# A change to a kernel

A Trainium2 kernel in raw Bass. Each change is traced through the code before it is run; then its result is given, and at the end why.

## The inputs

From the reference program:

~~~python
D_MODEL = 1024
BATCH = 1
SEQ = 512
DEPTH = 1
HEAD_DIM = 64
N_HEADS_A = 8
N_KV_A = 2
N_HEADS_B = 8
N_KV_B = 2
WIDTH_A = N_HEADS_A * HEAD_DIM
WIDTH_B = N_HEADS_B * HEAD_DIM
MIX_WIDTH = WIDTH_A + WIDTH_B
Q_BLOCK = 128
WINDOW = 128
GRID_W = 64
ROPE_THETA = 10000.0
EPS = 1e-6
D_FF = ((8 * D_MODEL + 3 * 256 - 1) // (3 * 256)) * 256
IN_COLS = (N_HEADS_A + 2 * N_KV_A + N_HEADS_B + 2 * N_KV_B) * HEAD_DIM
SPLITS = tuple(int(s) for s in np.cumsum([WIDTH_A, N_KV_A * HEAD_DIM, N_KV_A * HEAD_DIM,
                                           WIDTH_B, N_KV_B * HEAD_DIM])[:])
CHUNK = 64
MIX_WIDTH_2 = D_MODEL
ATTN_WIDTH = MIX_WIDTH_2 // 2
N_HEADS = 8
HEAD_DIM_2 = ATTN_WIDTH // N_HEADS
POOL_WIDTH = MIX_WIDTH_2 - ATTN_WIDTH
POOL_WINDOWS = (2, 4, 8, 16)
N_POOL_GROUPS = len(POOL_WINDOWS)
POOL_GROUP = POOL_WIDTH // N_POOL_GROUPS
IN_WIDTH = 3 * ATTN_WIDTH + N_HEADS + POOL_WIDTH
D_FF_2 = -(-(8 * D_MODEL) // (3 * 256)) * 256
def setup_inputs(seed=0):
    out = dict(first_inputs(seed))
    for name, value in second_inputs(seed + 1).items():
        if name != "x":
            out[name + "_2"] = value
    return out
def setup_inputs(seed=0):
    import zlib
    import numpy as np
    out = dict(_drawn_inputs(seed))
    spreads = {}
    factors = {'sink_b': 8.0}
    for name, (base, spread) in spreads.items():
        noise = np.random.default_rng([zlib.crc32(name.encode()), seed]).standard_normal(out[name].shape)
        drawn = base * np.exp(spread * noise) if base else spread * noise
        out[name] = __import__('jax').numpy.asarray(drawn.astype(out[name].dtype))
    for name, factor in factors.items():
        out[name] = (out[name] * factor).astype(out[name].dtype)
    return out
~~~

## The kernel

This version passes the check below. Parts that the changes do not touch are left out, as marked.

~~~python
from contextlib import ExitStack
import numpy as np
import concourse.bass as bass
from concourse import mybir
F32 = mybir.dt.float32
F32R = mybir.dt.float32r
BF16 = mybir.dt.bfloat16
ACT = mybir.ActivationFunctionType
ALU = mybir.AluOpType
P = 128
S = 512
D = 1024
# ... lines 13 to 18 left out
EPS = 1e-6
# ... lines 20 to 65 left out
STEPS = 4 * len(HEADS1)
# ... lines 67 to 122 left out
SUM_A = STEPS + TURN1 - 1
# ... lines 124 to 130 left out
RING_USES = [("sum", 0)]
for _t in range(TICK0, TICKS):
    RING_USES += [("middle", m) for m in MIDDLE if MIDDLE[m] == _t and m < 4]
    RING_USES += [("turn", _t - TURN1)] if 0 <= _t - TURN1 < STEPS else []
    RING_USES += [("sum", 1)] if _t == SUM_A else []
# ... lines 136 to 141 left out
def build(nc, x_in, w_in, wpool_in, cols_in, mats_in, rope_in, out):
    ctx = ExitStack()
    with ctx:
# ... lines 145 to 168 left out
        acc = place("acc", [P, S])
# ... lines 170 to 249 left out
        class Norm:
            def __init__(self, name, squared=True, added=True, summed=True):
# ... lines 252 to 255 left out
                if summed:
                    self.summed = sem(name + "_summed")
                    self.ready = sem(name + "_ready")
# ... lines 259 to 263 left out
        n_ga = Norm("n_groupA", squared=False)
        n_mp, n_fo = (Norm(n, summed=False) for n in ("n_mix", "n_down1"))
        n_in2, n_f2 = (Norm(n) for n in ("n_in2", "n_ffn2"))
        n_fin = Norm("n_final", summed=False)
# ... lines 268 to 304 left out
        class InPhase:
# ... lines 306 to 338 left out
            def low_count(self, m):
                return sum({"q": 2, "k": 2}.get(self.tiles[f][1], 1) for f in self.fins[:self.fin_count(m)])
# ... lines 341 to 365 left out
        def first_group(pe, c0, t0, h, order):
# ... lines 367 to 370 left out
            for k, j in order:
# ... lines 372 to 380 left out
                seen_j.add(j)
# ... lines 382 to 387 left out
        def sum_squares(pe, norm, n_added, source, bank, last=None):
# ... lines 389 to 393 left out
            ins.then_inc(norm.summed, 1)
        def down_last(name, half):
            return (banks[(TILE0[name] + KT - 1) % 4], banks[4])[half]
        def down_sum_begin(pe, full, half, bank):
            n = HALVES[half]
            pe.wait_ge(full.added, KT - 1)
            pe.matmul(bank[:, n], ones[:, :], acc[:, n], start=True, stop=False)
        def down_sum(pe, full, halves, half, bank):
# ... lines 402 to 405 left out
            pe.matmul(bank[:, n], ones[:, :], sw[:, (KT - 1) % 2, n], start=False, stop=True).then_inc(halves[half].summed, 1)
# ... lines 407 to 410 left out
        def pe_in(pe, ph):
# ... lines 412 to 419 left out
            for m in range(n + 4):
# ... lines 421 to 426 left out
                for what in ph.aux_at[m]:
                    kind, tile = what
                    a = ph.aux_index(what)
                    if a >= 2:
                        k2, t2 = ph.aux_order[a - 2]
                        if k2 == "sumsq":
                            pe.wait_ge(ph.norm.ready, 1)
# ... lines 434 to 438 left out
                    if kind == "sumsq":
                        pe.wait_ge(ph.norm.added, KT - 1)
                        pe.matmul(bank[:, :], ones[:, :], acc[:, :], start=True, stop=True).then_inc(ph.norm.summed, 1)
# ... lines 442 to 459 left out
        def vec_in(v, ph):
            n = len(ph.tiles)
            finished = 0
            for m in range(n + 5):
                if finished:
                    v.wait_ge(ph.fin.low, finished)
                if m < n:
# ... lines 467 to 471 left out
                    if m == 0:
                        v.wait_ge(ph.norm.ready, 1)
# ... lines 474 to 477 left out
                    v.tensor_tensor(tile_in(m)[rows, :], in_bank(ph, m)[rows, :], rstd[rows, :], ALU.mult)\
# ... lines 479 to 487 left out
                if 0 <= m - 4 < n and ph.tiles[m - 4][0] == "pool":
                    g = ph.tiles[m - 4][2]
                    v.wait_ge(ph.mix.high, g + 1)
                    v.scalar_tensor_tensor(ml[:, 4 + g, :], ph.aux_bank(("pool", m - 4))[:, :], col("pool_scale", g),
                                           mh[:, 4 + g, :].bitcast(F32), ALU.mult, ALU.subtract).then_inc(ph.mix.low, 1)
        def vec_work(v, ph, m):
            kind, what, i = ph.tiles[m]
            r = m % 2
            if kind == "pool":
# ... lines 497 to 503 left out
                while step < w:
# ... lines 505 to 507 left out
                    link(v, "v", v.tensor_tensor(o[:, step:S], src[:, step:S], src[:, 0:S - step], ALU.add))
                    src, step, turn = o, 2 * step, 1 - turn
                v.tensor_tensor(acc[:, 0:w], src[:, 0:w], cols[:, COLS["inv_count"]:COLS["inv_count"] + w], ALU.mult)\
                    .then_inc(v_link, 1)
                links["v"] += 1
                link(v, "v", v.scalar_tensor_tensor(tb[:, r, w:S], src[:, w:S], 1.0 / w, own[:, w:S], ALU.mult, ALU.subtract))
                v.tensor_tensor(tb[:, r, 0:w], acc[:, 0:w], own[:, 0:w], ALU.subtract).then_inc(ph.worked, 1)
            elif kind == "forget":
                v.wait_ge(bank_read, ph.t0 + m + 1)
                z, l, c = tile_in(m)[0:8, :], sw[0:8, r, :], tb[0:8, r, :]
                link(v, "v", v.tensor_scalar(z, z, col("b_forget", 0, slice(0, 8)), None, ALU.add))
                v.scalar_tensor_tensor(l, z, -1.0, z, ALU.mult, ALU.max).then_inc(ph.log, 1)
                v.wait_ge(ph.log, 3)
                link(v, "v", v.tensor_scalar(z, z, 0.0, None, ALU.min))
                link(v, "v", v.tensor_tensor_scan(c, z, l, 0.0, ALU.add, ALU.subtract))
                v.tensor_scalar(c, c, -1.0 / SCALE, None, ALU.mult).then_inc(ph.worked, 1)
# ... lines 524 to 604 left out
        def act_rstd(act, norm, bank, dst, count):
            act.wait_ge(norm.summed, 1)
            link(act, "a", act.activation(dst[:, :], bank[:, :], ACT.Ln, bias=col("eps"), scale=1.0 / count))
            act.activation(dst[:, :], dst[:, :], ACT.Exp, scale=-0.5).then_inc(norm.ready, 1)
# ... lines 609 to 652 left out
        def middle_bank(m):
            return ring_bank("middle", m) if m < 4 else bank1(m)
# ... lines 655 to 666 left out
        def ring_bank(what, x):
            return banks[4 + RING_USES.index((what, x)) % 2]
        def ring_free(pe, what, x):
            n = RING_USES.index((what, x))
            if n >= 2:
                last, y = RING_USES[n - 2]
                if last == "sum":
                    pe.wait_ge((n_x, n_ga)[y].ready, 1)
# ... lines 675 to 678 left out
        def pe_start(pe):
# ... lines 680 to 686 left out
            sum_squares(pe, n_x, KT, acc, ring_bank("sum", 0))
            for j in range(3):
                products(pe, bank1(j), j, [6, 7], hh, hl, 6, False, True).then_inc(used, 1)
        def pe_tick(pe, t):
# ... lines 691 to 711 left out
            if t == SUM_A:
                ring_free(pe, "sum", 1)
                sum_squares(pe, n_ga, 4, acc, ring_bank("sum", 1))
# ... lines 715 to 778 left out
        def pe_turn1(pe, n):
# ... lines 780 to 783 left out
            bank = ring_bank("turn", n)
# ... lines 785 to 801 left out
        def pe_out1(pe):
# ... lines 803 to 805 left out
            pe.wait_ge(n_ga.ready, 2)
# ... lines 807 to 814 left out
            pe.matmul(banks[6][:, :], ones[:, :], rh[:, :], start=False, stop=True).then_inc(n_gb.summed, 1)
            for d in range(3):
                out_piece(pe, d, 7).then_inc(used, 1)
            for u in range(3, len(UNITS)):
# ... lines 819 to 821 left out
                if u == 3:
                    pe.wait_ge(n_gb.ready, 1)
# ... lines 824 to 826 left out
                    if UNITS[u] == (5, 1) and k == 6:
                        half_sum(pe, 0, banks[6])
                    ins = out_piece(pe, u, k)
                ins.then_inc(first_half if half == 0 else used, 1)
        def half_sum(pe, half, bank):
            n = HALVES[half]
            pe.wait_ge(bank_read, TILE0["out1"] + UNITS.index((KT - 1, half)) + 1)
            pe.wait_ge(n_mh[half].added, 2)
            pe.matmul(bank[:, n], ones[:, :], acc[:, n], start=True, stop=False)
            pe.wait_ge(n_mh[half].squared, 3)
            pe.matmul(bank[:, n], ones[:, :], sw[:, (KT - 1) % 2, n], start=False, stop=True).then_inc(n_mh[half].summed, 1)
        def pe_halves(pe, c0, t0, h, half, order):
            n = HALVES[half]
            seen_k = -1
            for k, j in order:
                slot, bank = (c0 + j) % RING, banks[(t0 + j) % 4]
                first, last = (half, k) == (0, 0), (half, k) == (1, KT - 1)
                if first:
                    slot_wait(pe, c0 + j)
                if k > seen_k:
                    pe.wait_ge(h.low, KT * half + k + 1)
                    seen_k = k
                pe.matmul(bank[:, n], wh[:, slot, k, :], hh[:, k, n], start=first, stop=False, skip_group_check=True)
                pe.matmul(bank[:, n], wh[:, slot, k, :], hl[:, k, n], start=False, stop=False, skip_group_check=True)
                ins = pe.matmul(bank[:, n], wl[:, slot, k, :], hh[:, k, n], start=False, stop=last, skip_group_check=True)
                if last:
                    ins.then_inc(used, 1)
        def pe_gu1_first(pe):
            c0, t0 = CHUNK0["gu1"], TILE0["gu1"]
            pe.wait_ge(bank_read, t0 - 1)
            pe_halves(pe, c0, t0, h_ffn1, 0, [(k, j) for k in range(2) for j in range(2)] + [(k, 2) for k in range(2)]
                      + [(k, j) for k in (2, 3) for j in range(3)])
            half_sum(pe, 1, banks[7])
            pe_halves(pe, c0, t0, h_ffn1, 0, [(k, j) for k in (4, 5, 6) for j in range(3)] + [(k, 3) for k in range(7)]
                      + [(7, j) for j in range(4)])
            pe_halves(pe, c0, t0, h_ffn1, 1, [(k, j) for k in range(SPLIT) for j in range(4)]
                      + [(k, j) for j in range(4) for k in range(SPLIT, KT)])
        def vec_tick(v, t):
            if 0 <= t < STEPS:
                kind, qt, par, kt, vt, aux = HEADS1[t // 4]
                j, s = t % 4, t // 4
                lo, hi = key_range(kind, j)
                v.wait_ge(at1.scores, t + 1)
                if j == 0 and s >= PR1:
                    v.wait_ge(at1.turned, 4 * (s - PR1) + 4)
                v.tensor_scalar(pr1[:, s % PR1, j, lo * P:hi * P], banks[2 + t % 2][:, lo * P:hi * P], -SCALE,
                                negsink[:, aux:aux + 1] if kind == "window" else None,
                                ALU.mult, ALU.min, accum_out=negm[:, t % 8:t % 8 + 1]).then_inc(at1.maxed, 1)
            for m in V_TILES:
                if t == LOW[m, 0]:
                    vec_part1(v, m, 0)
            if 0 <= t - TURN1 < STEPS:
                n = t - TURN1
                q0, q1_ = query_range(HEADS1[n // 4][0], n % 4)
                v.wait_ge(at1.pt.high, n + 1)
                v.tensor_tensor(ptl[:, n % PT, q0 * P:q1_ * P], ring_bank("turn", n)[:, q0 * P:q1_ * P],
                                pth[:, n % PT, q0 * P:q1_ * P].bitcast(F32), ALU.subtract).then_inc(at1.pt.low, 1)
            if t % 4 == 1 and 4 < t <= STEPS + 1:
                s = t // 4 - 1
                c = slice(4 * s % 8, 4 * s % 8 + 4)
                v.wait_ge(at1.exped, 4 * s + 4)
                if s >= 2:
                    v.wait_ge(at1.normed, 4 * s - 4)
                if HEADS1[s][0] == "window":
                    v.wait_ge(at1.sinks, window_heads(s))
                    link(v, "v", v.tensor_tensor(rsum[:, c], rsum[:, c], esink[:, c], ALU.add))
                v.reciprocal(rden[:, c], rsum[:, c]).then_inc(at1.inverted, 1)
            for m in EARLY1:
                if t == DONE[m]:
                    vec_rotate(v, m)
            for m in ROPED:
                for par in range(2):
                    if t == LOW[m, par]:
                        vec_part1(v, m, par)
            for m in ROPED:
                if t == END[m] + 1:
                    vec_project1(v, m)
            for m in EARLY1:
                if t == COS[m]:
                    vec_cosine(v, m)
# ... lines 907 to 912 stand in the diff
                v.wait_ge(at1.lower, s + 1)
                v.tensor_tensor(o, banks[6 + s % 2][0:HD, :], o, ALU.add).then_inc(at1.added, 1)
            for m in range(len(IN1)):
                if t == SPLIT_LOW[m]:
                    vec_split(v, m + RING)
            for i in MIX:
                if t == MIX[i] + 1:
                    vec_mix_low(v, i)
        def window_heads(s):
            return len([h for h in HEADS1[:s + 1] if h[0] == "window"])
        def out1_of(s):
            kind, qt, par = HEADS1[s][0:3]
            return xres[HD * par:HD * par + HD, qt, :]
        def vec_project1(v, m):
            v.wait_ge(used, m + 1)
            if m == 0:
                v.wait_ge(n_x.ready, 1)
            if m in ROPED:
                dst, p = ta[:, slot1(m), :], before1(m)
                if p is not None:
                    v.wait_ge(f1.swapped[slot1(p)], 64 * (ROPED.index(p) // 2 + 1))
                    if p in EARLY1:
                        v.wait_ge(cosined0, EARLY1.index(p) + 1)
                    else:
                        v.wait_ge(f1.cosined, cosine_count(p))
                    if p in NORMED:
                        v.wait_ge(f1.squared, NORMED.index(p) + 1)
            else:
                dst = sq[:, :]
                if V_TILES.index(m):
                    v.wait_ge(f1.middle, middle_count(V_TILES[0]))
            v.tensor_tensor(dst, bank1(m)[:, :], rstd[:, :], ALU.mult).then_inc(bank_read, 1)
        def angles1(m):
            a, n = (krope, 0) if m == 0 else (rope, 0 if m in NORMED else 2)
            return a[:, n, :], a[:, n + 1, :]
        def vec_cosine(v, m):
            r = slot1(m)
            v.wait_ge(gained, 4)
            v.wait_ge(bank_read, m + 1)
            v.tensor_tensor(tb[:, r, :], ta[:, r, :], angles1(m)[0], ALU.mult).then_inc(cosined0, 1)
        def vec_rotate(v, m):
            r, n = slot1(m), EARLY1.index(m)
            v.wait_ge(f1.swapped[r], 64)
            link(v, "v", v.tensor_tensor(sw[:, r, :], sw[:, r, :], angles1(m)[1], ALU.mult))
            v.wait_ge(cosined0, n + 1)
            link(v, "v", v.tensor_tensor(tb[:, r, :], tb[:, r, :], sw[:, r, :], ALU.add))
            v.wait_ge(f1.factor, n + 1)
            v.tensor_tensor(tb[:, r, :], tb[:, r, :], hsq[:, n % 2, :], ALU.mult).then_inc(f1.early, 1)
        def vec_part1(v, m, par):
            what, i = IN1[m][1:]
            v.wait_ge(f1.part.high, PARTED.index((m, par)) + 1)
            if what == "v":
                v.tensor_tensor(v1[:, i, :, :, 1, :], middle_bank(m)[:, :].rearrange("p (b h d) -> p b h d", b=QB, h=2),
                                v1[:, i, :, :, 0, :].bitcast(F32), ALU.subtract).then_inc(f1.part.low, 1)
                return
            src = tb[:, slot1(m), :]
            _, own, other = list(pair())[par]
            if what == "q":
                q = q1[:, Q_ORDER.index(i) % 4, par, :]
                v.tensor_tensor(q[other], src[own], q[own].bitcast(F32), ALU.subtract).then_inc(f1.part.low, 1)
            else:
                v.tensor_tensor(kl1[i][own, par, :], src[own], kh1[i][own, par, :].bitcast(F32), ALU.subtract)\
                    .then_inc(f1.part.low, 1)
        def act_tick(act, t):
            for m in NORMED:
                if t == FACTOR[m]:
                    idx = NORMED.index(m)
                    act.wait_ge(f1.middle, middle_count(m))
                    act.activation(hsq[:, idx % 2, :], middle_bank(m)[:, :], ACT.Ln, bias=col("eps"))\
                        .then_inc(f1.logged, 1)
                    act.wait_ge(f1.logged, idx + 1)
                    act.activation(hsq[:, idx % 2, :], hsq[:, idx % 2, :], ACT.Exp, scale=-0.5).then_inc(f1.factor, 1)
            for m in V_TILES:
                if t == HIGH[m, 0]:
                    act_part1(act, m, 0)
            if 0 <= t - TURN1 < STEPS:
                n = t - TURN1
                q0, q1_ = query_range(HEADS1[n // 4][0], n % 4)
                act.wait_ge(at1.turned, n + 1)
                if n >= PT:
                    act.wait_ge(at1.valued, n + 1 - PT)
                act.activation(pth[:, n % PT, q0 * P:q1_ * P], ring_bank("turn", n)[:, q0 * P:q1_ * P], ACT.Copy)\
# ... lines 995 to 1030 left out
            if t == SUM_A + 1:
                act.wait_ge(n_ga.summed, 1)
                act.activation(rstd[:, :], ring_bank("sum", 1)[:, :], ACT.Ln, bias=col("eps"), scale=1.0 / 512)\
                    .then_inc(n_ga.ready, 1)
# ... lines 1035 to 1070 left out
        def gpsimd_tick(g, t):
            if t % 4 == 1 and 4 < t <= STEPS + 1:
                for n in range(t - 5, t - 1):
# ... lines 1074 to 1077 left out
                    g.tensor_scalar(p, p, rden[:, n % 8:n % 8 + 1], 1.0, ALU.mult, ALU.mult).then_inc(at1.normed, 1)
            for m in ROPED:
# ... lines 1080 to 1083 left out
                if t == COS[m]:
                    g.wait_ge(bank_read, m + 1)
                    g.wait_ge(f1.part.low, parted(before1(m)))
                    g.tensor_tensor(tb[:, r, :], ta[:, r, :], cos, ALU.mult).then_inc(f1.cosined, 1)
                if t == SIN[m]:
                    g.wait_ge(f1.swapped[r], 64 * (ROPED.index(m) // 2 + 1))
                    g.tensor_tensor(sw[:, r, :], sw[:, r, :], sin, ALU.mult).then_inc(f1.sined, 1)
                if t == ADD[m]:
                    g.wait_ge(f1.cosined, cosine_count(m))
                    g.wait_ge(f1.sined, cosine_count(m))
                    g.tensor_tensor(tb[:, r, :], tb[:, r, :], sw[:, r, :], ALU.add)\
                        .then_inc(f1.rotated if m in NORMED else f1.done, 1)
                if t == DONE[m] and m in NORMED:
# ... lines 1097 to 1099 left out
                    g.tensor_tensor(tb[:, r, :], tb[:, r, :], hsq[:, idx % 2, :], ALU.mult).then_inc(f1.done, 1)
            for i in range(7):
                if t == SQUARED[i]:
                    norm, total = (n_ga, acc) if i < 4 else (n_gb, sq)
                    o = xres[:, i, :]
                    g.wait_ge(at1.added, head_at(i, 1) + 1)
                    if i % 4 == 0:
                        g.tensor_tensor(total[:, :], o, o, ALU.mult).then_inc(norm.added, 1)
                    else:
                        if i > 1:
                            g.wait_ge(n_ga.added if i < 6 else n_gb.added, i if i < 4 else i - 1 if i == 5 else 2)
                        link(g, "g", g.tensor_tensor(rh[:, :], o, o, ALU.mult))
                        g.wait_ge(norm.added, i % 4)
                        g.tensor_tensor(total[:, :], total[:, :], rh[:, :], ALU.add).then_inc(norm.added, 1)
        def gpsimd_gains(g):
# ... lines 1115 to 1117 left out
            for a, name in enumerate(("k_norm", "k_swap")):
                g.tensor_scalar(krope[:, a, :], rope[:, a, :], col(name), 1.0, ALU.mult, ALU.mult).then_inc(gained, 1)
            for a, name in enumerate(("q_norm", "q_swap")):
                g.wait_ge(gained, a + 1)
                g.tensor_scalar(rope[:, a, :], rope[:, a, :], col(name), 1.0, ALU.mult, ALU.mult).then_inc(gained, 1)
# ... lines 1123 to 1142 left out
        def vec_mix_low(v, i):
# ... lines 1144 to 1146 left out
            v.scalar_tensor_tensor(mix_low(i), xres[:, i, :], col("group", i), mix_high(i).bitcast(F32), ALU.mult, ALU.subtract)\
                .then_inc(mixsplit1.low, 1)
        def act_tail1(act):
# ... lines 1150 to 1153 left out
            act.wait_ge(n_gb.summed, 1)
            act.activation(sq[:, :], banks[6][:, :], ACT.Ln, bias=col("eps"), scale=1.0 / 512).then_inc(ln_b, 1)
            act.wait_ge(ln_ratio, 1)
            act.activation(sq[:, :], sq[:, :], ACT.Exp, scale=-0.5).then_inc(n_gb.ready, 1)
# ... lines 1158 to 1160 left out
        EPS_SHARE = (EPS * D / P / (4 * P), EPS * EPS * D / P)
        first_half = sem("out1_first_halves")
        def vec_mix(v, u):
# ... lines 1164 to 1170 left out
            v.tensor_tensor(ta[:, d % 2, n], window[:, n], sq[:, n], ALU.mult).then_inc(mixed_parts, 1)
        def vec_mix_add(v, u):
# ... lines 1173 to 1176 left out
            v.tensor_tensor(mixed1[:, d, n], full[:, n], ta[:, d % 2, n], ALU.add).then_inc(bank_read, 1)
        def vec_half_square(v, d, half):
# ... lines 1179 to 1184 left out
            v.tensor_tensor(acc[:, n], acc[:, n], sw[:, d % 2, n], ALU.add).then_inc(norm.added, 1)
# ... lines 1186 to 1192 left out
        def vec_scale(v, jn, k, half):
            n = HALVES[half]
            v.scalar_tensor_tensor(ta[:, k % 2, n], jn.mixed[:, k, n], col(jn.post, k), rstd[:, n], ALU.mult, ALU.mult)\
                .then_inc(jn.scaled, 1)
        def vec_update(v, jn, k, half):
# ... lines 1198 to 1200 left out
            v.tensor_tensor(xres[:, k, n], xres[:, k, n], ta[:, k % 2, n], ALU.add).then_inc(jn.x_new, 1)
        def vec_half_low(v, jn, k, half):
            n = HALVES[half]
            v.wait_ge(jn.h.high, KT * half + k + 1)
            v.scalar_tensor_tensor(hl[:, k, n], xres[:, k, n], col(jn.pre, k), hh[:, k, n].bitcast(F32),
                                   ALU.mult, ALU.subtract).then_inc(jn.h.low, 1)
        def vec_h_low(v, k, h, pre):
            v.wait_ge(h.high, k + 1)
            v.scalar_tensor_tensor(hl[:, k, :], xres[:, k, :], col(pre, k), hh[:, k, :].bitcast(F32),
                                   ALU.mult, ALU.subtract).then_inc(h.low, 1)
        def vec_second_half(v, jn, ready):
            v.wait_ge(ready, 1)
# ... lines 1213 to 1221 left out
        def vec_take1(v):
            c0, g0 = CHUNK0["out1"], CHUNK0["gu1"]
            v.wait_ge(n_ga.ready, 2)
            v.wait_ge(ln_b, 1)
            v.tensor_tensor(sq[:, :], sq[:, :], rstd[:, :], ALU.subtract).then_inc(ln_ratio, 1)
            v.wait_ge(n_gb.ready, 1)
            for u in range(5):
                vec_mix(v, u)
                if u == 1:
                    v.wait_ge(n_mp.squared, 1)
                    v.tensor_tensor(acc[:, :], acc[:, :], sw[:, 0, :], ALU.add).then_inc(n_mp.added, 1)
                elif u > 1:
                    add_square(v, n_mp, u - 1, acc)
                vec_mix_add(v, u)
                vec_split(v, c0 + u + RING)
            for u in (5, 6, 7):
                vec_mix(v, u)
                if u == 5:
                    add_square(v, n_mp, 4, acc)
# ... lines 1241 to 1245 left out
            v.wait_ge(n_mh[0].ready, 1)
# ... lines 1247 to 1266 left out
            vec_second_half(v, join1, n_mh[1].ready)
        def act_h(act, k, x_new, h, pre, norm, before=0):
# ... lines 1269 to 1279 left out
        def act_half_rstd(act, norm, half, bank, eps=True):
            n = HALVES[half]
            act.wait_ge(norm.summed, 1)
# ... lines 1283 to 1286 left out
            act.activation(rstd[:, n], rstd[:, n], ACT.Exp, scale=-0.5).then_inc(norm.ready, 1)
# ... lines 1288 to 1318 left out
        def vec_sum_squares(v, jn):
            norm, s = jn.norm, jn.sqs
            v.wait_ge(norm.squared, 2 * KT)
            for k in range(0, KT, 2):
                v.tensor_tensor(s[:, k, :], s[:, k, :], s[:, k + 1, :], ALU.add).then_inc(norm.added, 1)
            for k in (0, 4):
                v.wait_ge(norm.added, k // 2 + 2)
                v.tensor_tensor(s[:, k, :], s[:, k, :], s[:, k + 2, :], ALU.add).then_inc(norm.added, 1)
            v.wait_ge(norm.added, 6)
            v.tensor_tensor(acc[:, :], s[:, 0, :], s[:, 4, :], ALU.add).then_inc(norm.added, 1)
# ... lines 1329 to 1421 left out
        def vec_attention2(v):
            for n in range(at2.n + VALUES + 3):
                if n < at2.n:
# ... lines 1425 to 1429 left out
                    v.tensor_scalar(pr2[:, s % PR2, j, lo * P:hi * P], banks[n % 3][:, lo * P:hi * P], -SCALE, None,
                                    ALU.mult, ALU.min, accum_out=negm[:, n % 8:n % 8 + 1]).then_inc(at2.maxed, 1)
# ... lines 1432 to 1481 left out
        def gpsimd_attention2(g):
            for n in range(at2.n):
# ... lines 1484 to 1486 left out
                g.tensor_scalar(p, p, rden[:, n % 8:n % 8 + 1], 1.0, ALU.mult, ALU.mult).then_inc(at2.normed, 1)
# ... lines 1488 to 1491 left out
        def add_square(eng, norm, k, dst, ring=sw):
# ... lines 1493 to 1495 left out
            else:
                eng.wait_ge(norm.added, k)
                eng.tensor_tensor(dst[:, :], dst[:, :], ring[:, k % 2, :], ALU.add).then_inc(norm.added, 1)
        def vec_down1(v):
            c0, t0, per, i0 = CHUNK0["down1"], TILE0["down1"], len(DOWN), CHUNK0["in2"]
            for d in range(KT - 1):
# ... lines 1502 to 1506 left out
                add_square(v, n_fo, d, acc)
            vec_last(v, 0)
            v.wait_ge(n_fh[0].ready, 1)
# ... lines 1510 to 1523 left out
            vec_second_half(v, join2, n_fh[1].ready)
# ... lines 1525 to 1579 left out
        def pe_gate_up(pe, gu, norm, n_added=None):
            for j in range(4):
                pe.wait_ge(low_split, gu.c0 + 4 + j + 1)
                if j == 3:
                    pe.wait_ge(norm.ready, 1)
                products(pe, banks[4 + j], (gu.c0 + j) % RING, range(KT), hh, hl, 0, True, True).then_inc(used, 1)
                if j == 0 and n_added is not None:
                    sum_squares(pe, norm, n_added, acc, banks[7])
# ... lines 1588 to 1592 left out
        def pe_gu2_first(pe):
            first_group(pe, gu2.c0, gu2.t0, h_ffn2, EARLY)
            rest_of_first_group(pe, gu2.c0, gu2.t0, 1)
            sum_squares(pe, n_f2, KT, acc, banks[7])
            for j in (2, 3):
                rest_of_first_group(pe, gu2.c0, gu2.t0, j)
        def vec_gate(v, gu, r, gate, up, i=0):
            v.wait_ge(used, gu.c0 + 4 * i + 2 * r + 1)
            v.tensor_tensor(ta[:, r, :], gate[:, :], rstd[:, :], ALU.mult).then_inc(bank_read, 1)
            v.wait_ge(used, gu.c0 + 4 * i + 2 * r + 2)
            v.tensor_tensor(sw[:, r, :], up[:, :], rstd[:, :], ALU.mult).then_inc(bank_read, 1)
        def vec_product(v, gu, r, i=0):
            v.wait_ge(gu.silu, 2 * i + r + 1)
            v.wait_ge(bank_read, gu.t0 + 4 * i + 2 * r + 2)
            v.tensor_tensor(tb[:, r, :], tb[:, r, :], sw[:, r, :], ALU.mult).then_inc(gu.product, 1)
# ... lines 1608 to 1611 left out
        def vec_gate_up(v, gu, norm):
            v.wait_ge(norm.ready, 1)
# ... lines 1614 to 1701 left out
        def vec_last_x(v, half):
# ... lines 1703 to 1707 left out
            v.tensor_tensor(xres[:, KT - 1, n], down_last("down2", half)[:, n], xres[:, KT - 1, n], ALU.add).then_inc(bank_read, 1)
        def vec_final(v, half):
            n = HALVES[half]
            v.wait_ge(n_eh[half].ready, 1)
            v.wait_ge(x_gained, KT + half)
            for k in range(KT):
                v.tensor_tensor(final[:, k, n], final[:, k, n], rstd[:, n], ALU.mult).then_inc(x_final, 1)
        def vec_down2(v):
            c0, t0, per = CHUNK0["down2"], TILE0["down2"], len(DOWN)
            for k in range(KT - 1):
# ... lines 1718 to 1721 left out
                v.tensor_tensor(xres[:, k, :], banks[(t0 + k) % 4][:, :], xres[:, k, :], ALU.add).then_inc(bank_read, 1)
                add_square(v, n_fin, k, acc)
# ... lines 1724 to 1755 left out
        def _(sp):
# ... lines 1757 to 1761 left out
            sp.dma_start(ident[:, :], mats_in[0]).then_inc(mats_loaded, 16)
            sp.dma_start(headmean[:, :], mats_in[2]).then_inc(mats_loaded, 16)
            sp.dma_start(mats_raw[:, :, :], mats_in[3:5].rearrange("m p n -> p m n")).then_inc(masks_loaded, 16)
            sp.dma_start(rope[:, :, :], rope_in).then_inc(rope_loaded, 16)
            def load(i, c, j):
                sp.wait_ge(low_split, RING * i + c + 1 - RING)
                src = w_in[c] if isinstance(i, int) else w_in[bass.ds(RING * i + c, 1), :, :, :].rearrange("o p k n -> (o p) k n")
                sp.dma_start(raw[:, j, :, :], src).then_inc(loaded[j], 16)
            for c in range(RING, 2 * RING):
                load(0, c, c % RING)
            for t in range(TICK0, TICKS):
                for m in range(len(IN1)):
                    if t == END[m] + 1 and m in ROPED and m != 1:
                        swap1(sp, m)
                    if t == SPLIT_LOW[m]:
                        load(0, m + 2 * RING, m % RING)
            sp.wait_ge(n_gb.summed, 1)
            sp.wait_ge(mixsplit1.low, 8)
            for i in range(4):
                sp.dma_start(xres[:, 2 * i:2 * i + 2, :], x_in[:, 2 * i:2 * i + 2, :]).then_inc(x_loaded[i], 16)
            over_chunks(sp, len(IN1) + 2 * RING, CHUNKS, load)
            for k in range(0, KT, 2):
                store(sp, 0, k, 2)
            store(sp, 1, 0, 2)
            store(sp, 1, 4, 2)
            store(sp, 1, 7, 1)
            sp.wait_ge(out_stored, 16 * 9)
        @block.gpsimd
        def _(g):
            gpsimd_gains(g)
            for t in range(TICK0, TICKS):
                gpsimd_tick(g, t)
            gpsimd_attention2(g)
        @block.scalar
        def _(act):
            act.preload_act_table_set("natural_log_exp_and_others")
            act.wait_ge(cols_loaded, 16)
            for k in range(KT):
                if k in (0, 2, 4):
                    act_split(act, k // 2)
                act.wait_ge(x_loaded[k // 2], 16)
                act.activation(hh[:, k, :], xres[:, k, :], ACT.Copy, scale=col("mix_pre", k)).then_inc(h_in1.high, 1)
                act_square(act, n_x, k, xres[:, k, :])
            act_constants(act)
            act_split(act, 3)
            act_rstd(act, n_x, ring_bank("sum", 0), rstd, D)
            act_split(act, RING)
            for t in range(TICK0, TICKS):
                act_tick(act, t)
            act_tail1(act)
            act_take1(act)
            for j in range(2):
                act_split(act, CHUNK0["gu1"] + RING + j)
            act_rstd(act, n_fp, banks[7], rstd, D)
            act.preload_act_table_set("silu_and_others")
            act_gate_up(act, gu1)
            act.preload_act_table_set("natural_log_exp_and_others")
            act_down1(act)
            act_in(act, in2)
            act_attention2(act)
            for k in range(KT):
                act_split(act, CHUNK0["out2"] + k + RING)
                act_h(act, k, bank_read, h_ffn2, "norm2", n_f2, TILE0["out2"])
            for j in range(2):
                act_split(act, CHUNK0["gu2"] + RING + j)
            act_rstd(act, n_f2, banks[7], rstd, D)
            act.preload_act_table_set("silu_and_others")
            act_gate_up(act, gu2)
            act.preload_act_table_set("natural_log_exp_and_others")
            act_down2(act)
        @block.vector
        def _(v):
            v.memset(cs[:, :].bitcast(F32), 0.0).then_inc(cs_zeroed, 1)
            for k in range(KT):
                if k in (0, 2, 4):
                    vec_split(v, k // 2)
                vec_h_low(v, k, h_in1, "mix_pre")
                if k >= 1:
                    add_square(v, n_x, k - 1, acc)
            add_square(v, n_x, KT - 1, acc)
# ... lines 1842 to 1849 stand in the diff
            vec_split(v, CHUNK0["gu1"] + RING)
            vec_split(v, CHUNK0["gu1"] + RING + 1)
            vec_gate_up(v, gu1, n_fp)
            vec_down1(v)
            vec_in(v, in2)
            vec_attention2(v)
            for k in range(KT):
                v.wait_ge(used, CHUNK0["out2"] + k + 1)
                v.tensor_tensor(xres[:, k, :], banks[(TILE0["out2"] + k) % 4][:, :], xres[:, k, :], ALU.add).then_inc(bank_read, 1)
                vec_split(v, CHUNK0["out2"] + k + RING)
                v.wait_ge(bank_read, TILE0["out2"] + k + 1)
                vec_h_low(v, k, h_ffn2, "norm2")
                add_square(v, n_f2, k, acc)
            for j in range(2):
                vec_split(v, CHUNK0["gu2"] + RING + j)
            vec_gate_up(v, gu2, n_f2)
            vec_down2(v)
        @block.tensor
        def _(pe):
            pe_start(pe)
            for t in range(TICK0, TICKS):
                pe_tick(pe, t)
            pe_out1(pe)
            pe_gu1_first(pe)
            pe_gate_up(pe, gu1, n_fp, 7)
            pe_down(pe, "down1", gu1, n_fo, n_fh)
            pe_in(pe, in2)
            pe_attention2(pe)
            pe_out2(pe)
            pe_gu2_first(pe)
            pe_gate_up(pe, gu2, n_f2)
            pe_down(pe, "down2", gu2, n_fin, n_eh)
            down_sum(pe, n_fin, n_eh, 1, banks[6])
def _tiles(w, columns=None):
    if columns is not None:
        w = w[:, columns]
    k, n = w.shape
    return w.reshape(k // P, P, n // P, P).transpose(2, 1, 0, 3)
def _pairs(i):
    return list(range(i * HD, i * HD + HD)) + list(range((i + 4) * HD, (i + 4) * HD + HD))
def _per_feature(v):
    return v.reshape(-1, P).T
def kernel(**inputs):
    import numpy as _np
    import concourse.bacc as _bacc
    from concourse.bass_utils import run_bass_kernel_spmd as _run
    a = {k: _np.asarray(v) for k, v in inputs.items()}
    f = _np.float32
    w1 = a["w_in"][0]
    pair_cols = [c for i in range(4) for c in _pairs(i)]
    qa, ka, va, qb, kb, vb = (w1[:, s:e] for s, e in ((0, 512), (512, 640), (640, 768), (768, 1280), (1280, 1408), (1408, 1536)))
    parts1 = {("k", 0): ka, ("k", 1): kb, ("v", 0): va, ("v", 1): vb}
    parts1.update({("q", i): qa[:, _pairs(i)] for i in range(4)})
    parts1.update({("q", 4 + i): qb[:, _pairs(i)] for i in range(4)})
    order1 = _np.concatenate([parts1[what, i] for _, what, i in IN1], axis=1)
    rows1 = pair_cols + [512 + c for c in pair_cols]
    w2 = a["w_in_2"][0]
    forget = _np.zeros((D, P), f)
    forget[:, 0:8] = w2[:, 1536:1544]
    pool_v_k = [w2[:, o + P * g:o + P * g + P] for g in range(4) for o in (1544, 1024, 512)]
    order2 = _np.concatenate(pool_v_k + [forget, w2[:, 0:512]], axis=1)
    def gate_up(gate, up):
        return _np.stack([_tiles(gate), _tiles(up)], axis=1).reshape(2 * FT, P, CH, P)
    def down(w):
        t = _np.zeros((KT, P, len(DOWN) * CH, P), f)
        t[:, :, 0:FT, :] = w.reshape(FT, P, KT, P).transpose(2, 1, 0, 3)
        return t.reshape(KT, P, len(DOWN), CH, P).transpose(0, 2, 1, 3, 4).reshape(KT * len(DOWN), P, CH, P)
    stream = _np.ascontiguousarray(_np.concatenate([
        _tiles(order1), _tiles(a["w_out"][0][rows1, :]), gate_up(a["w_gate"][0], a["w_up"][0]), down(a["w_down"][0]),
        _tiles(order2), _tiles(a["w_out_2"][0]), gate_up(a["w_gate_2"][0], a["w_up_2"][0]), down(a["w_down_2"][0])]))
    cols = _np.zeros((P, NCOLS), f)
    def put(name, v):
        cols[:v.shape[0], COLS[name]:COLS[name] + v.shape[1]] = v
    put("mix_pre", _per_feature(a["norm_mix_pre"][0]))
    put("q_norm", _np.tile(a["q_norm_a"][0], 2)[:, None])
    put("k_norm", _np.tile(a["k_norm_a"][0], 2)[:, None])
    swapped = [p ^ HALF for p in range(P)]
    put("q_swap", _np.tile(a["q_norm_a"][0], 2)[swapped][:, None])
    put("k_swap", _np.tile(a["k_norm_a"][0], 2)[swapped][:, None])
    put("sink", _np.broadcast_to(a["sink_b"][0], (P, 8)))
# ... lines 1930 to 1965 left out
~~~

## The check

Each version is built for the chip and then run in the instruction-level simulator with its race detector on. The run must end, and the outputs must be finite and agree with the reference within bounds. A version can fail by a data race, a semaphore race, a deadlock, NaN or inf, wrong values, a read of memory that it has not written, or a refusal by the build. The simulator fills memory that was never written with NaN and refuses most reads of bytes that still belong to an earlier tile.

## Change 1, to the kernel above

~~~diff
--- before.py
+++ after.py
@@ -907,6 +907,9 @@
             for m in V_TILES:
                 if t == END[m] + 1:
                     vec_project1(v, m)
+            if t == SUM_A + 1:
+                v.wait_ge(n_ga.summed, 1)
+                v.tensor_scalar(acc[:, :], ring_bank("sum", 1)[:, :], EPS_SHARE[0], EPS_SHARE[1], ALU.mult, ALU.add).then_inc(n_ga.ready, 1)
             if t > OUT_LAG and (t - OUT_LAG) % 4 == 1:
                 s = (t - OUT_LAG) // 4
                 o = out1_of(s)
@@ -1842,8 +1845,6 @@
             vec_split(v, 3)
             for t in range(TICK0, TICKS):
                 vec_tick(v, t)
-            v.wait_ge(n_ga.summed, 1)
-            v.tensor_scalar(acc[:, :], ring_bank("sum", 1)[:, :], EPS_SHARE[0], EPS_SHARE[1], ALU.mult, ALU.add).then_inc(n_ga.ready, 1)
             vec_mix_low(v, 7)
             vec_take1(v)
             vec_sum_squares(v, join1)
~~~

### Trace

1. The hunks.
   - Hunk 1 adds to `vec_tick` at `t == SUM_A + 1` a wait on `n_ga.summed >= 1`. A `tensor_scalar` follows, from `ring_bank("sum", 1)` (PSUM bank 4 or 5) into `acc` in SBUF, incrementing `n_ga.ready`. It stands after the V projections and before the head-output add.
   - Hunk 2 removes the same two instructions after the tick loop, before `vec_mix_low(v, 7)`. The wait moves with its instruction.

2. Does the added operation have legal operands and written inputs? It has one PSUM input, an SBUF fp32 output and two immediates, which VectorE may use. PE writes the bank at `t == SUM_A` with `sum_squares(pe, n_ga, 4, acc, ring_bank("sum", 1))`, whose last matmul ends with `ins.then_inc(norm.summed, 1)`. That count closes both the read of the sum and the overwrite of `acc`, because PE has finished reading `acc` by then.

3. Can another engine still write `acc`? GpSimd uses `total = acc` only for `i < 4`. Those are the four `n_ga.added` counts passed to PE's `sum_squares`; from i = 4 on the total is `sq`. VectorE's next printed writes of `acc` are in `vec_take1`, after `v.wait_ge(n_ga.ready, 2)`. `acc` holds on the printed lines.

4. Can the new position deadlock? PE needs four additions, and i = 3 needs `at1.added >= head_at(3, 1) + 1`. VectorE makes that count at `OUT_LAG + 4*s + 1`. STEPS is 4 × the number of heads, 64 with 16, so `SUM_A + 1 = 64 + TURN1`. If group A comes first, s is about 7 and the tick is OUT_LAG + 29, well before. Even s = 14 gives OUT_LAG + 57. The values of `HEADS1`, `OUT_LAG` and `TURN1` are left out, so this is not proved, but no printed line shows a cycle.

5. Is `n_ga.ready` ambiguous? ACT adds one at `SUM_A + 1` and VectorE adds one, in either order. The printed later waits, `pe.wait_ge(n_ga.ready, 2)` and `v.wait_ge(n_ga.ready, 2)`, need both. In `ring_free`, a wait for 1 on `n_ga` would need a ring use two places after `("sum", 1)`. At SUM_A, `_t - TURN1 = STEPS - 1` is the last turn and the sum is appended after it. Only a late middle tile could follow, and `MIDDLE` is left out. No semaphore race appears.

6. What else did the late increment order? Before, `n_ga.ready == 2` meant that VectorE had issued every tick, the last head additions from `banks[6 + s % 2]` among them. Now PE may pass that wait earlier, and `pe_out1` writes `banks[6]`. The matmul with `rh` stops that group, but its opening lines and their other waits (803 to 814) are left out. For s = 14 the reader uses bank 6 at OUT_LAG + 57. Whether an `at1.added` wait covers it cannot be read, so this stays open as a lesser risk.

7. Who else reads the sum bank at that time? ACT at the same tick has `act.wait_ge(n_ga.summed, 1)` and `act.activation(rstd[:, :], ring_bank("sum", 1)[:, :], ACT.Ln, ...)`. VectorE now has `v.wait_ge(n_ga.summed, 1)` and reads all 128 partitions of the same bank. One matmul increment releases both, and neither waits for the other's `n_ga.ready`. Their destinations, `rstd` and `acc`, differ, so the bytes do not conflict, but the bank does. The Trainium skill's PSUM page states that ScalarE and VectorE reading one bank and quadrant together raise `PSUM_COLLISION`, reads against reads included, and that colliding reads mostly return wrong data.

8. Did the old place order these reads? VectorE read after all its ticks, among them the wait `v.wait_ge(at1.lower, s + 1)` of the last head; ACT's side of that count is left out. Elsewhere a shared bank is read in turn: `v.wait_ge(at1.pt.high, n + 1)` precedes VectorE's read of a turn bank that ACT reads too. The added block has no such wait.

9. By rank, the unordered ACT and VectorE reads of the sum bank come first. Their overlap depends on the schedule, but both sit at the same tick and open on one count. The possible early write of bank 6 comes second and would be the same kind of fault. Values, legality and initialisation hold on the printed lines. The forecast is a PSUM bank conflict; a pass remains possible if read against read is not reported.

Verdict before the run: it fails with a data race (chance of passing: 45 in 100).

### Result

The version failed with a data race.

~~~text
PsumBankConflict: PSUM bank conflict (core 0): Activation READ(bank5) and the earlier DVE READ(bank5) both use PSUM bank 5, partitions 0-31, and nothing orders them: the earlier instruction is DVE instruction #250 and engine Activation is only synchronized with DVE instructions through #247.
Prior Instruction I-2672 : DVE TensorScalarPtr wait:S[n_groupA_summed]>=1 out=[dt.float32@acc_58_set:[[512, 128], [1, 512]]] in=[dt.float32@bank5_set:[[512, 128], [1, 512]], 0.000000015625, 0.000000000008] op0=AluOpType.mult reverse0=False op1=AluOpType.add reverse1=False apply_transpose=False is_tensor_scalar_addr=False is_scalar_tensor_tensor=False is_tensor_tensor_scan=False negate_second_output=False  update:S[n_groupA_ready]++1
Current Instruction I-1168 : ACT Activation wait:S[n_groupA_summed]>=1 out=[dt.float32@rstd_59_set:[[512, 128], [1, 512]]] in=[dt.float32@bank5_set:[[512, 128], [1, 512]], dt.float32@cols_69_set+81:[[106, 128], [1, 1]], 0.001953125, 0] func=ActivationFunctionType.Ln  update:S[n_groupA_ready]++1
~~~

## Trying a fix

Step 7 found it: DVE instruction #250 and ACT's `Ln` both read `bank5` after `n_groupA_summed` reaches 1; ACT knows DVE only through #247. VectorE must wait for ACT's `n_ga.ready`. Step 6's lost order for bank 6 needs all `at1.added` counts on PE.

~~~diff
--- before.py
+++ after.py
@@ -805,4 +805,5 @@
             pe.wait_ge(at1.pt.low, STEPS)
             pe.wait_ge(n_ga.ready, 2)
+            pe.wait_ge(at1.added, STEPS // 4)
             for k in range(4):
                 out_piece(pe, 2, k)
@@ -909,5 +910,5 @@
                     vec_project1(v, m)
             if t == SUM_A + 1:
-                v.wait_ge(n_ga.summed, 1)
+                v.wait_ge(n_ga.ready, 1)
                 v.tensor_scalar(acc[:, :], ring_bank("sum", 1)[:, :], EPS_SHARE[0], EPS_SHARE[1], ALU.mult, ALU.add).then_inc(n_ga.ready, 1)
             if t > OUT_LAG and (t - OUT_LAG) % 4 == 1:
~~~

The first count of `n_ga.ready` can only be ACT's, since VectorE adds its own after the wait, so ACT's read of `bank5` is complete; `n_ga.summed` follows through ACT. The PE wait restores the head additions that the old count implied. A deadlock remains possible if a left-out ACT line ahead of `Ln` needs a later VectorE operation of that tick, which seems unlikely. A pass is likely. Chance of passing: 84 in 100.

The patched version passed the check.

The run confirms that the two hunks together pass the check; the patched version was not run on a chip. `v.wait_ge(n_ga.ready, 1)` cures the reported fault and gives up the overlap of the two bank reads. "needs all `at1.added` counts on PE" is a guess over lines 807 to 814, of which only the first two are printed, in the patch's context; no run tested that wait alone, and the message did not ask for it, so it may be more order than needed.

## Why change 1 failed

The deciding rule comes from the Trainium skill's PSUM page: two engines that access one bank and quadrant at the same time collide, even when both only read. Where such reads overlap on a chip, the page reports `PSUM_COLLISION` and mostly wrong data; whether they overlap on a given run was not measured. Before the change VectorE's read stood after all ticks, likely ordered through waits on ACT's later work, which are partly left out.

The trace in hindsight. The forecast was right. Step 7 decided it.

Steps 2, 3 and 5 hold on the printed lines. Step 4's ticks rest on an assumed 16 heads and an assumed order, and it said they were not proved. Step 8's account of the old place rests partly on left-out lines.

Step 6's doubt about an early write of bank 6 rests on left-out lines too. The patched version keeps the moved block but adds a PE wait for all head additions, so its pass does not show whether the doubt was justified.

To carry over. When a PSUM read is moved to an earlier tick, list the other engines that read or write that bank in the same quadrants around that tick. A shared wait on the producer does not order two readers; one of them must come after the other's completion, by a wait on its count or through a chain of other waits.
